# A change to a kernel

A Trainium2 kernel in raw Bass. Each change is traced through the code before it is run; then its result is given, and at the end why.

## The inputs

From the reference program:

~~~python
D_MODEL = 1024
BATCH = 1
SEQ = 512
DEPTH = 2
N_A_LAYERS = DEPTH // 2
N_B_LAYERS = DEPTH - N_A_LAYERS
SSM_EXPAND = 2
D_INNER = SSM_EXPAND * D_MODEL
SSM_HEAD_DIM = 64
SSM_HEADS = D_INNER // SSM_HEAD_DIM
SSM_GROUPS = 4
SSM_STATE = 128
CONV_WIDTH = 4
CHUNK = 256
CONV_DIM = D_INNER + 2 * SSM_GROUPS * SSM_STATE
SSM_IN_DIM = D_INNER + CONV_DIM + SSM_HEADS
MLA_HEADS = 16
QK_NOPE = 64
QK_ROPE = 32
V_HEAD = 64
Q_LORA = 384
KV_LORA = 256
ROPE_BASE = 10000.0
Q_BLOCK = 128
MLA_IN_DIM = Q_LORA + MLA_HEADS * V_HEAD
EPS = 1e-6
DEPTH_2 = 1
GRID_W = 64
CTX_LEN = 256
HEAD_DIM = 128
N_Q_HEADS = 8
N_KV_HEADS = 2
Q_PER_KV = N_Q_HEADS // N_KV_HEADS
ROPE_THETA = 10000.0
GLA_HEADS = 4
GLA_DK = D_MODEL // (2 * GLA_HEADS)
GLA_DV = D_MODEL // GLA_HEADS
GLA_GATE_RANK = 16
GLA_GATE_NORM = 16.0
GLA_CHUNK = 64
D_FF = 4 * D_MODEL
N_CTX_GROUPS = 6
D_IN = int(sum(IN_SIZES))
IN_OFFSETS = tuple(int(o) for o in np.cumsum(IN_SIZES)[:-1])
_drawn_inputs = setup_inputs
def setup_inputs(seed=0):
    out = dict(first_inputs(seed))
    for name, value in second_inputs(seed + 1).items():
        if name != "x":
            out[name + "_2"] = value
    return out
def setup_inputs(seed=0):
    import zlib
    import numpy as np
    out = dict(_drawn_inputs(seed))
    spreads = {}
    factors = {'g_pre': 4.94,
     'ssm_conv_b': 5.26,
     'ssm_g_out': 7.669,
     'kv_g_in': 8.0,
     'kv_g_latent': 8.0,
     'mla_g_q': 8.0,
     'g_final': 5.455,
     'ctx_2': 3.895,
     'c_ctx_2': 3.172,
     'norm1_2': 8.0,
     'q_norm_2': 8.0,
     'k_norm_2': 8.0,
     'w_gk_fwd_2': 5.293,
     'b_gk_fwd_2': 27.152,
     'w_gk_bwd_2': 4.656,
     'b_gk_bwd_2': 24.318,
     'gla_norm_2': 26.761,
     'norm2_2': 17.282,
     'ssm_D': 3.173}
    for name, (base, spread) in spreads.items():
        noise = np.random.default_rng([zlib.crc32(name.encode()), seed]).standard_normal(out[name].shape)
        drawn = base * np.exp(spread * noise) if base else spread * noise
        out[name] = jnp.asarray(drawn.astype(out[name].dtype))
    for name, factor in factors.items():
        out[name] = (out[name] * factor).astype(out[name].dtype)
    return out
~~~

## The kernel

This version passes the check below. Parts that the changes do not touch are left out, as marked.

~~~python
import numpy as np
import concourse.bass as bass
from concourse import mybir
from concourse.alu_op_type import AluOpType as ALU
from contextlib import ExitStack, contextmanager
F32 = mybir.dt.float32
F32R = mybir.dt.float32r
BF16 = mybir.dt.bfloat16
I32 = mybir.dt.int32
U8 = mybir.dt.uint8
ACT = mybir.ActivationFunctionType
AX = mybir.AxisListType
P = 128
T = 512
TT = T // P
D = 1024
DC = D // P
# ... lines 18 to 22 left out
HP = 64
# ... lines 24 to 28 left out
NH = GROUPS * GH
TAPS = 4
MH = 16
NOPE, ROPE, VH = 64, 32, 64
QK = NOPE + ROPE
QL, KVL = 384, 256
QLC, KVC = QL // P, KVL // P
CTX = 256
TA = T + CTX
HD = 128
KVH, QH, QPK = 2, 8, 4
GLH, DK, DV = 4, 128, 256
GATE_NORM = 16.0
LEVELS = (64, 32, 16, 8, 4, 2, 1)
# ... lines 43 to 53 left out
LN_EXP = "natural_log_exp_and_others"
BIG = -1e30
V_CONV = 0
V_QN, V_KN, V_GLAT, V_GQ = 120, 121, 122, 124
V_BADA, V_GPRE, V_GOUT, V_GKV = 128, 176, 192, 208
V_GFIN, V_N1, V_N2, V_C, V_CC = 216, 224, 232, 240, 248
V_BGF, V_BGB, V_GLAN = 256, 260, 264
VCOLS = 266
CCH = 24
TWO_PI_PARTS = (6.28125, float(np.float32(0.0019350051879882812)),
                float(2 * np.pi - 6.28125 - float(np.float32(0.0019350051879882812))))
PI_IN = 3.1415925
ADA = 12
ADA_W = 4
ADA_BLOCKS = ADA // ADA_W
def _unit_table():
# ... lines 70 to 88 left out
    table, first = {}, 0
# ... lines 90 to 93 left out
UNITS, N_UNITS = _unit_table()
# ... lines 95 to 111 left out
class Steps:
    def __init__(self, eng, sem):
        self.eng, self.sem, self.n, self.base = eng, sem, 0, 0
# ... lines 115 to 117 left out
    def wait(self):
        self.eng.wait_ge(self.sem, self.base + self.n)
# ... lines 120 to 125 left out
def _build(nc, ins, out):
    KB = 1024
    ctx = ExitStack()
    with ctx:
        base = -(-nc.sbuf_base // 32) * 32
        SLAB = 205 * KB
        ctx.enter_context(nc.sbuf_tensor("slab", [P, SLAB // 4], F32))
        def at(name, shape, dtype, offset):
# ... lines 134 to 136 left out
        class Region:
            def __init__(self, start, end):
                self.at, self.end = start, end
            def __call__(self, name, shape, dtype=F32):
                size = int(np.prod(shape[1:])) * mybir.dt.size(dtype)
                t = at(name, shape, dtype, self.at)
                self.at += (size + 31) // 32 * 32
                assert self.at <= self.end, (name, self.at, self.end)
                return t
        sems = {}
        def sem(name):
            if name not in sems:
                sems[name] = ctx.enter_context(nc.semaphore(name))
            return sems[name]
        fixed = Region(0, 152 * KB)
        resid = fixed("resid", [P, DC, T])
        ah = fixed("ah", [P, DC, T], F32R)
        al = fixed("al", [P, DC, T], F32R)
# ... lines 155 to 158 left out
        ctx_f = at("ctx_f", [P, DC, CTX], F32, fixed.at - DC * CTX * 4)
        ada_raw = [at(f"ada_raw{k}", [P, 2, ADA_W * P], F32, a)
# ... lines 161 to 173 left out
        ident = fixed("ident", [P, P])
        ones = fixed("ones", [P, P])
        swap = fixed("swap", [P, P])
        ident_b = fixed("ident_b", [P, P], BF16)
        later_b = fixed("later_b", [P, P], BF16)
        earlier_b = fixed("earlier_b", [P, P], BF16)
        level_mask = fixed("level_mask", [P, 2, len(LEVELS), P], U8)
        vec = fixed("vec", [P, 3 * P])
        c_act = fixed("c_act", [P, DC, 2])
# ... lines 183 to 189 left out
        ROPE_AT = slice(NOPE, QK)
        rope_cs = at("rope_cs", [P, 2, T], F32, fixed.at - 2 * GLH * DK * 4)
        small = fixed("small", [P, 2])
        qgain = fixed("qgain", [P, 1])
        ssm_a = fixed("ssm_a", [32, 4])
        dcol = fixed("dcol", [P, NH // 2])
        ps = ctx.enter_context(nc.psum_tensor("ps", [P, 8, T], F32))
        def bank(n, parts=slice(0, P), cols=slice(0, T)):
            return ps[parts, n, cols]
        HEAD_BANKS = ((2, 3), (4, 5))
        ARENA, ARENA_END = 152 * KB, SLAB
        raw_loaded = [sem("raw_loaded0"), sem("raw_loaded1")]
        hi_ready, lo_ready, unit_done = sem("hi_ready"), sem("lo_ready"), sem("unit_done")
        acc_free = [sem("acc_free0"), sem("acc_free1")]
        ada_loaded = [sem(f"ada_loaded{k}") for k in range(3)]
        consts_in, rows_in, tokens_in, ready = sem("consts_in"), sem("rows_in"), sem("tokens_in"), sem("ready")
        stage_done = sem("stage_done")
        norm_sq_ready, norm_sq_used = sem("norm_sq_ready"), sem("norm_sq_used")
        norm_rstd, norm_v_ready, norm_hi = sem("norm_rstd"), sem("norm_v_ready"), sem("norm_hi")
        norm_lo = sem("norm_lo")
# ... lines 210 to 227 left out
        def here(eng):
            eng.sem_inc(sem("waits_ended"), 1)
        def unit(stage, i, n):
            first, per, _, _ = UNITS[stage]
            return first + i * per + n
        def slot(stage, n):
            first, per, trips, _ = UNITS[stage]
            assert trips == 1 or per % 2 == 0
            return (first + n) % 2
        def loads_of(stage, i, n):
            first, per, _, _ = UNITS[stage]
            return 16 * ((first + n) // 2 + 1) + i * (8 * per)
        def following(stage, n, ahead=2):
# ... lines 241 to 314 left out
        r = Region(ARENA, ARENA_END)
        x_tok = r("x_tok", [P, TT, D])
        ctx_tok = r("ctx_tok", [P, CTX // P, D])
        vrows = r("vrows", [P, 3, P])
# ... lines 319 to 329 stand in the diff
        ncum = r("ncum", [P, TT, NH])
# ... lines 331 to 347 left out
        dt_at = r.at
# ... lines 349 to 352 left out
        state = r("state", [P, GH * HP])
        seg = r("seg", [P, 2, 2 * CW])
        carry = r("carry", [P, 2, SSM_CHUNK])
        r2 = Region(b_at + 4 * T * 4, b_at + 8 * T * 4)
        xdt = r2("xdt", [P, TT, GH * HP])
        r2 = Region(b_at + 12 * T * 4, b_at + 16 * T * 4)
# ... lines 359 to 364 stand in the diff
        gates = r("gates", [P, DC, T])
# ... lines 366 to 379 left out
        r2 = Region(raw_at, ARENA_END)
        ckv_raw = r2("ckv_raw", [P, KVC, T])
        cq_raw = r2("cq_raw", [P, QLC, T])
        kr_raw = r2("kr_raw", [P, T])
        def load_unit(sp, stage, i, n):
            s, size = slot(stage, n), UNITS[stage][3][n]
            src = unit_source(stage, i, n)
# ... lines 387 to 401 stand in the diff
            nc.gpsimd.tensor_tensor(flat(wl, s, size), flat(raw, s, size), flat(wh, s, size).bitcast(F32),
                                    ALU.subtract).then_inc(lo_ready, 1)
        def split_high(act, stage, i, n, size=None):
# ... lines 405 to 420 left out
        def accumulate(dst, w_hi, w_lo, x_hi, x_lo, before=None):
            n = len(w_hi)
            for k in range(n):
# ... lines 424 to 427 left out
                ins = nc.tensor.matmul(dst, w_lo[k], x_hi[k], start=False, stop=k == n - 1)
            return ins
        def project(dst, stage, n, x_hi, x_lo, k, m, cols=None, before=None):
# ... lines 431 to 434 left out
        def done(eng, k, count=None, of=None):
            if of is not None:
                eng.wait_ge(of, count)
            eng.sem_inc(stage_done, 1)
            eng.wait_ge(stage_done, 3 * k)
        NORM_BANK = 6
        def norm_pe(pe, name, n=T):
            k, sq, _, c, _ = NORM_AT[name]
            if k:
                pe.wait_ge(norm_rstd, 2 * k - 1)
            for j in range(sq, sq + c):
                pe.wait_ge(norm_sq_ready, j + 1)
                nc.tensor.matmul(bank(NORM_BANK)[:, 0:n], ones[:], norm_sq[:, j % 2, 0:n],
                                 start=j == sq, stop=j == sq + c - 1).then_inc(norm_sq_used, 1)
        def norm_act(act, name, src, width, n=T, after=None):
            k, sq, written, c, _ = NORM_AT[name]
            for j in range(sq, sq + c):
                if j >= 2:
                    act.wait_ge(norm_sq_used, j - 1)
                if after is not None:
                    act.wait_ge(after, j - sq + 1)
                nc.scalar.activation(norm_sq[:, j % 2, 0:n], src(j - sq), ACT.Square).then_inc(norm_sq_ready, 1)
            act.wait_ge(norm_sq_used, sq + c)
            nc.scalar.activation(norm_ln[:, 0:n], bank(NORM_BANK)[:, 0:n], ACT.Ln, bias=EPS,
                                 scale=1.0 / width).then_inc(norm_rstd, 1)
            act.wait_ge(norm_rstd, 2 * k + 1)
            if written:
                act.wait_ge(norm_v_ready, written)
            nc.scalar.activation(rstd[:, 0:n], norm_ln[:, 0:n], ACT.Exp, scale=-0.5).then_inc(norm_rstd, 1)
        def norm_high(act, name, dst, shift=None, n=T, at_=0, count=None):
            written = NORM_AT[name][2] + at_
            for j in range(count or NORM_AT[name][4]):
                act.wait_ge(norm_v_ready, written + j + 1)
                if shift is None:
                    ins = nc.scalar.activation(dst(j), norm_v[:, (written + j) % 3, 0:n], ACT.Copy)
                else:
                    ins = nc.scalar.activation(dst(j), norm_v[:, (written + j) % 3, 0:n], ACT.Identity, bias=shift(j))
                ins.then_inc(norm_hi, 1)
        def norm_dve(dve, name, src, gain, hi, lo, shift=None, n=T, at_=0, count=None):
            k, _, written, _, c = NORM_AT[name]
            written, c = written + at_, count or c
            dve.wait_ge(norm_rstd, 2 * k + 2)
            for j in range(c + 1):
                w = written + j
                if j < c:
                    if w >= 3:
                        dve.wait_ge(norm_hi, w - 2)
                        dve.wait_ge(norm_lo, w - 2)
                    nc.vector.scalar_tensor_tensor(norm_v[:, w % 3, 0:n], src(j), gain(j), rstd[:, 0:n],
                                                   ALU.mult, ALU.mult).then_inc(norm_v_ready, 1)
                if j:
                    dve.wait_ge(norm_v_ready, w)
                    dve.wait_ge(norm_hi, w)
                    nc.vector.scalar_tensor_tensor(lo(j - 1), norm_v[:, (w - 1) % 3, 0:n],
                                                   0.0 if shift is None else shift(j - 1), hi(j - 1).bitcast(F32),
                                                   ALU.add, ALU.subtract).then_inc(norm_lo, 1)
        def norm_chunk(eng, name, at_=0):
            return lambda k: eng.wait_ge(norm_lo, NORM_AT[name][2] + at_ + k + 1)
        def norm_written(eng, name):
            eng.wait_ge(norm_lo, NORM_AT[name][2] + NORM_AT[name][4])
        V = lambda c, n=1: vec[:, c:c + n]
        col = lambda tensor, c: tensor[:, bass.ds(c, 1)].rearrange("p a n -> p (a n)")
        chunk = lambda tensor, off=0: (lambda j: tensor[:, off + j])
        one = lambda name: ins[name]
        row_sources = [("ssm_conv_w", V_CONV), ("ssm_conv_b", V_CONV + TAPS * CCH), ("q_norm_2", V_QN), ("k_norm_2", V_KN),
                       ("kv_g_latent", V_GLAT), ("mla_g_q", V_GQ), ("b_ada_2", V_BADA), ("g_pre", V_GPRE),
                       ("ssm_g_out", V_GOUT), ("kv_g_in", V_GKV), ("g_final", V_GFIN), ("norm1_2", V_N1),
                       ("norm2_2", V_N2), ("c_2", V_C), ("c_ctx_2", V_CC), ("b_gk_fwd_2", V_BGF), ("b_gk_bwd_2", V_BGB),
                       ("gla_norm_2", V_GLAN)]
        def as_rows(ap):
# ... lines 505 to 537 stand in the diff
                    for a in range(2):
                        ins_ = nc.tensor.matmul(bank(5)[:, 2 * (block * ADA_W + j) + a:2 * (block * ADA_W + j) + a + 1],
                                                mod_part[:, block % 2, a, j * P:(j + 1) * P], ones[:, 0:1], start=True, stop=True)
                ins_.then_inc(sem("mod_summed"), 1)
            def projections(stage, i, g):
                for n in range(10):
                    unit_ready(pe, stage, i, n)
                    pe.wait_ge(acc_free[n % 2], i * 9 + (ACC0[stage][n % 2] + n // 2 + 1))
                    project(bank(n % 2), stage, n, chunk(ah), chunk(al), DC, P).then_inc(unit_done, 1)
                    if n in (6, 8):
                        modulation(g, n // 2 - 3)
                    if stage == "ssm_first" and n == 3:
                        pe.wait_ge(sem("cum_ready"), 3)
                        for j, (src, t) in enumerate([(dt_v, t) for t in range(TT)] + [(cum, t) for t in range(TT)] + [(dt_w, t) for t in range(2)]):
                            ins_ = nc.tensor.transpose(bank(4)[:, j * NH:(j + 1) * NH], src[:, t * P:(t + 1) * P], ident[0:NH, 0:NH])
                        ins_.then_inc(sem("dtok_ready"), 1)
            def heads(g):
# ... lines 555 to 595 left out
                def outputs(h):
                    pair, part = h // 2, slice(HP * (h % 2), HP * (h % 2) + HP)
# ... lines 598 to 632 left out
            with trips(pe, GROUPS - 1) as g:
                heads(g)
                projections("ssm", g, g + 1)
                output("ssm", g, g, 10, 5)
            heads(GROUPS - 1)
# ... lines 638 to 658 stand in the diff
            nc.scalar.activation(dt_e[:], dt_e[:], ACT.Exp, scale=-1.0).then_inc(sem("dt_act"), 1)
            act.wait_ge(sem("dt_act"), 2)
            nc.scalar.activation(dt_l[:], dt_e[:], ACT.Ln, bias=1.0).then_inc(sem("dt_act"), 1)
            act.wait_ge(consts_in, N_CONSTS)
            nc.scalar.activation(ssm_a[:, 2:3], ssm_a[:, 1:2], ACT.Exp).then_inc(sem("dt_act"), 1)
            act.wait_ge(sem("cum_ready"), 2)
# ... lines 665 to 670 stand in the diff
                        act.wait_ge(sem("conv_ready"), g * 6 + AHEAD)
# ... lines 672 to 677 stand in the diff
                    nc.scalar.activation(o, o, ACT.Silu).then_inc(sem("x_ready"), 1)
                def gate(c):
                    act.wait_ge(unit_done, unit(stage, i, 6 + c) + 1 + CREDIT)
                    nc.scalar.activation(zs[:, c], bank(c % 2), ACT.Silu).then_inc(acc_free[c % 2], 1)
# ... lines 682 to 696 stand in the diff
                    b0, b1 = HEAD_BANKS[h % 2]
                    for j in range(4):
                        k, cols = j // 2, (slice(0, W0), slice(W0, CW))[j % 2]
                        nc.scalar.activation(seg[:, h % 2, k * CW + cols.start:k * CW + cols.stop], bank((b0, b1)[k])[:, cols],
# ... lines 701 to 706 stand in the diff
                    nc.scalar.activation(norm_sq[:, p % 2], xs[:, p], ACT.Square).then_inc(sem("gsq_ready"), 1)
                act.wait_ge(sem("gsq_used"), g * 4 + 4 + AHEAD)
                nc.scalar.activation(norm_ln[:], bank(4), ACT.Ln, bias=EPS, scale=4.0 / DI).then_inc(sem("grstd"), 1)
                act.wait_ge(sem("grstd"), g * 2 + 1)
                nc.scalar.activation(rstd[:], norm_ln[:], ACT.Exp, scale=-0.5).then_inc(sem("grstd"), 1)
                for p in range(4):
                    act.wait_ge(sem("gv_ready"), g * 4 + p + 1)
# ... lines 714 to 720 stand in the diff
            heads(GROUPS - 1)
            for w in range(4):
                split_ahead(act, "ssm_last", 0, w)
            done(act, 2)
        def dve_start(dve):
            nc.vector.memset(wgk[:], 0.0).then_inc(sem("wgk_zeroed"), 1)
            nc.vector.memset(ones[:], 1.0)
            dve.sem_inc(acc_free[0], 1)
            dve.sem_inc(acc_free[1], 1)
            count_ahead(dve, "dve")
            st = Steps(dve, sem("start_steps"))
            dve.wait_ge(sem("vec_ready"), 1)
            nc.vector.tensor_copy(vec[:, 0:127], bank(7)[:, 0:127])
            nc.vector.tensor_copy(vec[:, P:P + 138], bank(7)[:, P:P + 138]).then_inc(sem("vec_copied"), 1)
            dve.wait_ge(consts_in, N_CONSTS)
            nc.vector.tensor_copy(ident_b[:], ident[:])
            nc.vector.tensor_copy(level_mask[:].rearrange("p a l n -> p (a l n)"), level_rows[:])
            nc.vector.tensor_copy(later_b[:], tables[:, 0])
            nc.vector.tensor_copy(earlier_b[:], tables[:, 1])
# ... lines 740 to 749 stand in the diff
            st.wait()
            MAGIC = 1.5 * 2.0 ** 23
            for k in range(2):
                quarter = 0.25 if k == 0 else 0.0
                dst = turn
                st(nc.vector.tensor_scalar(dst[R], ang[R], 1.0 / (2 * np.pi), quarter, ALU.mult, ALU.add))
                st.wait()
                st(nc.vector.tensor_scalar(dst[R], dst[R], MAGIC, None, ALU.add))
                st.wait()
                st(nc.vector.tensor_scalar(dst[R], dst[R], MAGIC, None, ALU.subtract))
                st.wait()
                o = red2 if k == 0 else red
                part = ang
                for m, c in enumerate(TWO_PI_PARTS):
                    st(nc.vector.scalar_tensor_tensor(o[R], dst[R], -c, part[R], ALU.mult, ALU.add))
                    st.wait()
                    part = o
                if k == 0:
# ... lines 768 to 780 stand in the diff
            nc.vector.tensor_scalar(dt_u[:], bank(0, slice(0, NH)), ssm_a[:, 0:1], None, ALU.add).then_inc(sem("dt_u"), 1)
# ... lines 782 to 784 left out
            st(nc.vector.scalar_tensor_tensor(dt_v[:], dt_u[:], 0.0, dt_l[:], ALU.max, ALU.add))
            st.wait()
            st(nc.vector.tensor_scalar(dt_a[:], dt_v[:], ssm_a[:, 2:3], -1.0, ALU.mult, ALU.mult))
            st.wait()
            for k in range(2):
                c = slice(k * SSM_CHUNK, (k + 1) * SSM_CHUNK)
                nc.vector.tensor_tensor_scan(cum[:, c], ones_row[:], dt_a[:, c], 0.0, ALU.mult, ALU.add).then_inc(sem("cum_ready"), 1)
            dve.wait_ge(sem("cum_ready"), 2)
            st(nc.vector.tensor_copy(cum_b[0:NH], cum[:]))
            st.wait()
            st(nc.vector.tensor_tensor(part_f[:], cum[:], cum_b[0:NH], ALU.subtract))
            st.wait()
            st(nc.vector.tensor_copy(part_b[:], part_f[:]))
            st.wait()
            st(nc.vector.tensor_copy(cum_b[NH:2 * NH], part_b[:]))
            st(nc.vector.tensor_tensor(part_f[:], part_f[:], part_b[:], ALU.subtract))
            st.wait()
# ... lines 802 to 805 left out
            st.wait()
# ... lines 807 to 812 left out
            nc.vector.tensor_scalar(flat3(ncum), bank(4)[:, w:2 * w], -1.0, None, ALU.mult).then_inc(sem("dtok_copied"), 1)
            nc.vector.tensor_copy(flat3(wtok), bank(4)[:, 2 * w:2 * w + 2 * NH]).then_inc(sem("dtok_copied"), 1)
            st(nc.vector.memset(conv_in[:, :, 0:PAD], 0.0))
            st.wait()
            def convolution(stage, i, g):
                taps = vec[:, V_CONV:V_CONV + (TAPS + 1) * CCH].rearrange("p (t c) -> p c t", c=CCH)
                for dst, src in ((conv_g[:, 0:4], taps[:, bass.ds(g * 4, 4)]), (conv_g[:, 4:5], taps[:, bass.ds(g + 16, 1)]),
                                 (conv_g[:, 5:6], taps[:, bass.ds(g + 20, 1)]), (gout_g[:], vec[:, bass.ds(g * 4 + V_GOUT, 4)]),
                                 (dcol_g[:], dcol[:, bass.ds(g * 4, 4)]), (dtok_g[:], dtok[:, :, bass.ds(g * GH, GH)]),
                                 (ncum_g[:], ncum[:, :, bass.ds(g * GH, GH)]), (wtok_g[:], wtok[:, :, bass.ds(g * GH, GH)])):
                    st(nc.vector.tensor_copy(dst, src))
                st.wait()
                nc.vector.tensor_copy(head_b[:], rows_b[:, bass.ds(g * GH, GH)].unsqueeze(2).broadcast_to([3 * NH, GH, P])).then_inc(sem("heads_in"), 1)
                def modulate(m):
                    block, pair = divmod(m, DC // 2)
                    dve.wait_ge(ada_loaded[m % 3], g * (16 * ADA // 3) + 16 * (m // 3 + 1))
                    if block == 2 and pair == 0:
                        dve.wait_ge(sem("mod_summed"), g * ADA_BLOCKS + 1)
                    elif pair:
                        dve.wait_ge(sem("ada_used"), g * ADA + m)
                    for k in range(2):
                        if k:
                            st.wait()
                        for a in range(2):
                            o, w, scale = mod_part[:, block % 2, a], ada_raw[m % 3][:, k], c_act[:, 2 * pair + k, a:a + 1]
                            if pair + k == 0:
                                ins_ = nc.vector.tensor_scalar(o, w, scale, None, ALU.mult)
                            else:
                                ins_ = nc.vector.scalar_tensor_tensor(o, w, scale, o, ALU.mult, ALU.add)
                            if k + a < 2:
                                st(ins_)
                    ins_.then_inc(sem("ada_used"), 1)
# ... lines 845 to 850 stand in the diff
                    st(nc.vector.tensor_scalar(o, conv_in[:, n, PAD:PAD + T], conv_g[:, n, PAD:PAD + 1],
                                               conv_g[:, n, TAPS:TAPS + 1], ALU.mult, ALU.add))
                    for k in range(PAD):
                        st.wait()
                        ins_ = nc.vector.scalar_tensor_tensor(o, conv_in[:, n, k:k + T], conv_g[:, n, k:k + 1], o, ALU.mult, ALU.add)
                        if k + 1 < PAD:
# ... lines 857 to 864 stand in the diff
                bias = vec[:, bass.ds(g * ADA + V_BADA, ADA)].unsqueeze(2).broadcast_to([P, ADA, 2])
                nc.vector.tensor_tensor(mod[:, bass.ds(g * ADA, ADA)], bank(5)[:, 0:2 * ADA].rearrange("p (c a) -> p c a", a=2),
                                        bias, ALU.add).then_inc(sem("mod_taken"), 1)
            def heads(g):
                split = lambda ap: ap.rearrange("p (h d) -> p h d", d=HP)
                spread = lambda ap: ap.unsqueeze(2).broadcast_to([P, GH, HP])
# ... lines 871 to 884 left out
                def take(pair):
                    dve.wait_ge(sem("y_ready"), g * GH + 2 * pair + 2 + AHEAD)
                    nc.vector.scalar_tensor_tensor(xs[:, pair], xs[:, pair], dcol_g[:, pair:pair + 1], bank(6 + pair % 2),
                                                   ALU.mult, ALU.add).then_inc(sem("y_taken"), 1)
# ... lines 889 to 899 left out
                for p in range(5):
# ... lines 901 to 906 left out
                    if p:
                        dve.wait_ge(sem("ghi_ready"), g * 4 + p)
                        nc.vector.tensor_tensor(bl[:, p - 1], norm_v[:, (p - 1) % 3], bh[:, p - 1].bitcast(F32),
                                                ALU.subtract).then_inc(sem("glo_ready"), 1)
                dve.wait_ge(sem("glo_ready"), g * 4 + 4)
            def output(stage, i, n0):
                for w in range(4):
                    dve.wait_ge(unit_done, unit(stage, i, n0 + w) + 1 + CREDIT)
                    for c in range(2):
# ... lines 916 to 921 stand in the diff
                convolution("ssm", g, g + 1)
                output("ssm", g, 10)
                take_modulation(g + 1)
            st.leave(GROUPS - 1)
            heads(GROUPS - 1)
# ... lines 927 to 931 left out
            st.wait()
# ... lines 933 to 936 left out
        def pe_mla(pe):
# ... lines 938 to 948 left out
            def project_head(h, s):
                first = isinstance(h, int) and h == 0
                unit_ready(pe, "mla_heads", h, 0)
                pe.wait_ge(acc_free[0], h + (ACC0["mla_heads"][0] + 1))
                project(bank(0), "mla_heads", 0, chunk(bh), chunk(bl), KVC, P,
                        before=norm_chunk(pe, "ckv") if first else None).then_inc(unit_done, 1)
                unit_ready(pe, "mla_heads", h, 1)
                pe.wait_ge(acc_free[1], h + (ACC0["mla_heads"][1] + 1))
                project(bank(1, slice(0, QK)), "mla_heads", 1, chunk(bh, KVC), chunk(bl, KVC), QLC, QK,
                        before=norm_chunk(pe, "cq") if first else None).then_inc(unit_done, 1)
# ... lines 959 to 993 left out
            def outputs(h, pair, s):
# ... lines 995 to 997 left out
                part = slice(VH * s, VH * s + VH)
# ... lines 999 to 1162 left out
            def gate(pair):
                dve.wait_ge(sem("o_ready"), pair * 2 + 2 + AHEAD)
                dve.wait_ge(sem("o_high"), pair + AHEAD)
                nc.vector.tensor_tensor(norm_v[:, 0], bank(5), col(gates, pair), ALU.mult).then_inc(sem("o_taken"), 1)
# ... lines 1167 to 1229 left out
        before = r("before", [P, 2, TT, P + 1])
# ... lines 1231 to 1238 left out
        r2 = Region(norm_v_at, norm_v_at + 3 * T * 4)
        gate_l = r2("gate_l", [P, TA])
        gate_u = r2("gate_u", [P, TA])
        r2 = Region(norm_v_at, norm_v_at + 3 * T * 4)
        dist = r2("dist", [P, 2, T])
        q_hat = r2("q_hat", [P, T])
        r2 = Region(gos_at, gos_at + 2 * T * 4)
# ... lines 1246 to 1828 left out
        def pe_end(pe):
# ... lines 1830 to 1838 left out
            def block(i):
                def hidden(k):
                    pe.wait_ge(sem("hid_low"), i * DC + k + 1 + AHEAD)
                for n in range(2 * DC):
# ... lines 1843 to 1845 left out
                    ready = {0: norm_chunk(pe, "norm2"), DC: hidden}.get(n)
# ... lines 1847 to 1887 left out
        def dve_end(dve):
# ... lines 1889 to 1892 left out
            with trips(dve, UNITS["out"][2]) as i:
# ... lines 1894 to 1897 left out
                for n in range(2):
                    dve.wait_ge(unit_done, i * 2 + (unit("out", 0, n) + 1 + CREDIT))
                    o = col(resid, i * 2 + n)
                    nc.vector.scalar_tensor_tensor(o, bank(n), gate_pair[:, n:n + 1], o, ALU.mult, ALU.add).then_inc(acc_free[n], 1)
# ... lines 1902 to 1906 left out
            def block(i):
                for n in range(DC + 1):
# ... lines 1909 to 1917 left out
                    if n:
                        dve.wait_ge(sem("hid_high"), i * DC + n)
                        nc.vector.tensor_tensor(bl[:, n - 1], norm_v[:, (n - 1) % 2], bh[:, n - 1].bitcast(F32), ALU.subtract).then_inc(sem("hid_low"), 1)
                for c in range(DC):
                    dve.wait_ge(unit_done, i * 16 + (unit("mlp", 0, DC + c) + 1 + CREDIT))
                    nc.vector.scalar_tensor_tensor(resid[:, c], bank(c % 2), mod[:, 5 * DC + c, 0:1], resid[:, c], ALU.mult,
                                                   ALU.add).then_inc(acc_free[c % 2], 1)
# ... lines 1925 to 1929 left out
        def sp_end(sp):
            for t in range(TT):
                sp.wait_ge(sem("out_copied"), 2 * t + 2)
                sp.dma_start(out[0, t * P:(t + 1) * P, :], o_tok[:, t]).then_inc(stored, 16)
            sp.wait_ge(stored, 16 * TT)
# ... lines 1935 to 1944 stand in the diff
            sp.dma_start(axsin[:], ins["k_axsin"]).then_inc(consts_in, 16)
            sp.dma_start(small[:], ins["k_small"]).then_inc(consts_in, 16)
            sp.dma_start(level_rows[:], ins["k_levels"]).then_inc(consts_in, 16)
            sp.dma_start(ssm_a[:, 0:1], ins["ssm_dt_bias"].rearrange("a h -> h a"), allow_slow_non_contiguous=True).then_inc(consts_in, 16)
            sp.dma_start(ssm_a[:, 1:2], ins["ssm_A_log"].rearrange("a h -> h a"), allow_slow_non_contiguous=True).then_inc(consts_in, 16)
            sp.dma_start(d_all[:], ins["ssm_D"].broadcast_to([P, NH])).then_inc(consts_in, 16)
            sp.wait_ge(sem("wgk_zeroed"), 1)
# ... lines 1952 to 1967 stand in the diff
            pool.sem_inc(lo_ready, CREDIT)
# ... lines 1969 to 2017 left out
def constants():
    i = np.arange(P)
    ident = np.eye(P, dtype=np.float32)
# ... lines 2021 to 2026 left out
    half = HD // 2
# ... lines 2028 to 2032 left out
    small = np.zeros((P, 2), np.float32)
# ... lines 2034 to 2049 left out
def kernel(**inputs):
# ... lines 2051 to 2055 left out
    ins = {name: nc.dram_tensor(name, a.shape, mybir.dt.from_np(a.dtype), kind="ExternalInput").ap()
# ... lines 2057 to 2061 left out
~~~

## The check

Each version is built for the chip and then run in the instruction-level simulator with its race detector on. The run must end, and the outputs must be finite and agree with the reference within bounds. A version can fail by a data race, a semaphore race, a deadlock, NaN or inf, wrong values, a read of memory that it has not written, or a refusal by the build. The simulator fills memory that was never written with NaN and refuses most reads of bytes that still belong to an earlier tile. The race detector takes semaphore waits and drains, with what follows from them, as order. Queue order serves between TensorE's matmuls and transposes, except in the row-tile case below; on another engine it does not order a compute instruction's write after an earlier compute instruction's read, whatever the distance. It also counts as data races, when nothing orders them, two engines on one PSUM bank and 32-partition quadrant, reads included; two matmuls from different row tiles of one tiling mode into one bank and quadrant; and two Pool instructions in which different Q7 cores both read or both write the same 16 partitions, the cores being counted from each operand's start partition. A wait on an engine's compute instruction covers its earlier compute instructions. Most reads of SBUF or PSUM bytes last written under another tensor's name are refused, padding included.

## Change 1, to the kernel above

~~~diff
--- before.py
+++ after.py
@@ -202,7 +202,7 @@
         hi_ready, lo_ready, unit_done = sem("hi_ready"), sem("lo_ready"), sem("unit_done")
         acc_free = [sem("acc_free0"), sem("acc_free1")]
         ada_loaded = [sem(f"ada_loaded{k}") for k in range(3)]
-        consts_in, rows_in, tokens_in, ready = sem("consts_in"), sem("rows_in"), sem("tokens_in"), sem("ready")
+        consts_in, rows_in, tokens_in, ready = sem("consts_in"), sem("rows_in"), [sem("tokens_in0"), sem("tokens_in1")], sem("ready")
         stage_done = sem("stage_done")
         norm_sq_ready, norm_sq_used = sem("norm_sq_ready"), sem("norm_sq_used")
         norm_rstd, norm_v_ready, norm_hi = sem("norm_rstd"), sem("norm_v_ready"), sem("norm_hi")
@@ -319,11 +319,7 @@
         tables = r("tables", [P, 2, P])
         d_all = r("d_all", [P, NH])
         level_rows = r("level_rows", [P, 2 * len(LEVELS) * P])
-        pos_i = r("pos_i", [P, T], I32)
-        ang = r("ang", [P, T])
-        turn = r("turn", [P, T])
-        red = r("red", [P, T])
-        red2 = r("red2", [P, T])
+        start_end = r.at
         r = Region(ARENA, ARENA_END)
         cum = r("cum", [32, T])
         dtok = r("dtok", [P, TT, NH])
@@ -359,6 +355,10 @@
         xw = r2("xw", [P, 2, GH * HP])
         r2 = Region(dt_at, ARENA_END)
         dt_u, dt_e, dt_l, dt_v, dt_a, dt_w, dt_t = (r2(f"dt_{k}", [32, T]) for k in "uelvawt")
+        assert dt_at >= start_end
+        r2 = Region(dt_at, ARENA_END)
+        pos_i = r2("pos_i", [P, T], I32)
+        ang, turn, red, red2 = (r2(name, [P, T]) for name in ("ang", "turn", "red", "red2"))
         r2 = Region(norm_v_at, norm_v_at + 3 * T * 4)
         part_f, part_b, ones_row = r2("part_f", [32, T]), r2("part_b", [32, T], BF16), r2("ones_row", [32, SSM_CHUNK])
         r = Region(ARENA, ARENA_END)
@@ -387,15 +387,13 @@
             sp.wait_ge(lo_ready, unit(stage, i, n) - 1 + CREDIT)
             here(sp)
             sp.dma_start(flat(raw, s, size, src.shape[1]), src).then_inc(raw_loaded[s], 16)
-        def load_ada(sp, g, m):
+        def load_ada(act, g, m):
             block, pair = divmod(m, DC // 2)
             if not (isinstance(g, int) and m < 3):
-                sp.wait_ge(sem("ada_used"), g * ADA + m - 2)
-            here(sp)
+                act.wait_ge(sem("ada_used"), g * ADA + m - 2)
+                here(act)
             src = ada[:, 2 * pair:2 * pair + 2, bass.ds(g * (ADA * P) + block * (ADA_W * P), ADA_W * P)]
-            sp.dma_start(ada_raw[m % 3][:], src).then_inc(ada_loaded[m % 3], 16)
-        def ada_after(n):
-            return {0: (0, 1), 1: (2,), 4: (3,), 5: (4,), 6: (5,), 7: (6, 7), 8: (8, 9), 9: (10, 11)}.get(n, ())
+            act.dma_start(ada_raw[m % 3][:], src).then_inc(ada_loaded[m % 3], 16)
         def split_low(pool, stage, i, n):
             s, size = slot(stage, n), UNITS[stage][3][n]
             pool.wait_ge(hi_ready, unit(stage, i, n) + 1)
@@ -505,33 +503,38 @@
             names = "abcd"[:len(ap.shape)]
             v = ap.rearrange(" ".join(names) + " -> (" + " ".join(names) + ")") if len(ap.shape) > 1 else ap
             return v.rearrange("(r p) -> r p", p=P)
-        N_ROWS, N_CONSTS = 16 * len(row_sources), 16 * 13
+        N_ROWS, N_CONSTS = 16 * len(row_sources), 16 * 10
+        CTX_BANKS = (1, 2, 3, 5)
         def pe_start(pe):
             pe.sem_inc(unit_done, CREDIT)
             count_ahead(pe, "pe")
-            pe.wait_ge(rows_in, N_ROWS)
-            pe.wait_ge(consts_in, N_CONSTS)
-            for t, rows in enumerate((127, 128, 10)):
-                ins_ = nc.tensor.transpose(bank(7)[:, t * P:t * P + rows], vrows[0:rows, t, :], ident[0:rows, 0:rows])
-            ins_.then_inc(sem("vec_ready"), 1)
-            pe.wait_ge(tokens_in, 32)
+            pe.wait_ge(sem("ident_in"), 16)
             for c in range(DC):
+                if c % (DC // 2) == 0:
+                    pe.wait_ge(tokens_in[c // (DC // 2)], 16)
                 if c >= 2:
                     pe.wait_ge(sem("x_copied"), c - 1)
                 for t in range(TT):
                     ins_ = nc.tensor.transpose(bank(3 + c % 2)[:, t * P:(t + 1) * P], x_tok[:, t, c * P:(c + 1) * P], ident[:])
                 ins_.then_inc(sem("x_turned"), 1)
+            pe.wait_ge(rows_in, N_ROWS)
+            for t, rows in enumerate((127, 128, 10)):
+                ins_ = nc.tensor.transpose(bank(7)[:, t * P:t * P + rows], vrows[0:rows, t, :], ident[0:rows, 0:rows])
+            ins_.then_inc(sem("vec_ready"), 1)
+            pe.wait_ge(sem("vec_copied"), 1)
+            norm_pe(pe, "pre")
+            pe.wait_ge(sem("ctx_in"), 16)
+            pe.wait_ge(sem("x_copied"), DC)
             for c in range(DC):
-                if c >= 2:
-                    pe.wait_ge(sem("ctx_copied"), c - 1)
                 for t in range(CTX // P):
-                    ins_ = nc.tensor.transpose(bank(5 + c % 2)[:, t * P:(t + 1) * P], ctx_tok[:, t, c * P:(c + 1) * P], ident[:])
-                ins_.then_inc(sem("ctx_turned"), 1)
-        def pe_mamba(pe):
-            norm_pe(pe, "pre")
+                    ins_ = nc.tensor.transpose(bank(CTX_BANKS[c // 2])[:, c % 2 * CTX + t * P:c % 2 * CTX + (t + 1) * P],
+                                               ctx_tok[:, t, c * P:(c + 1) * P], ident[:])
+                if c % 2:
+                    ins_.then_inc(sem("ctx_turned"), 1)
             unit_ready(pe, "dt", 0, 0)
             pe.wait_ge(acc_free[0], 1 + ACC0["dt"][0])
             project(bank(0, slice(0, NH)), "dt", 0, chunk(ah), chunk(al), DC, NH, before=norm_chunk(pe, "pre")).then_inc(unit_done, 1)
+        def pe_mamba(pe):
             def modulation(g, block):
                 pe.wait_ge(sem("ada_used"), g * ADA + (DC // 2) * (block + 1))
                 for j in range(ADA_W):
@@ -546,7 +549,7 @@
                     project(bank(n % 2), stage, n, chunk(ah), chunk(al), DC, P).then_inc(unit_done, 1)
                     if n in (6, 8):
                         modulation(g, n // 2 - 3)
-                    if stage == "ssm_first" and n == 3:
+                    if stage == "ssm_first" and n == 1:
                         pe.wait_ge(sem("cum_ready"), 3)
                         for j, (src, t) in enumerate([(dt_v, t) for t in range(TT)] + [(cum, t) for t in range(TT)] + [(dt_w, t) for t in range(2)]):
                             ins_ = nc.tensor.transpose(bank(4)[:, j * NH:(j + 1) * NH], src[:, t * P:(t + 1) * P], ident[0:NH, 0:NH])
@@ -638,21 +641,18 @@
             output("ssm_last", 0, GROUPS - 1, 0, 0)
         def act_start(act):
             count_ahead(act, "act")
+            nc.scalar.preload_act_table_set(LN_EXP)
             for c in range(DC):
                 act.wait_ge(sem("x_turned"), c + 1)
                 nc.scalar.activation(resid[:, c], bank(3 + c % 2), ACT.Copy).then_inc(sem("x_copied"), 1)
+            for m in range(3):
+                load_ada(act, 0, m)
+            norm_act(act, "pre", chunk(resid), D, after=sem("x_copied"))
             split_high(act, "dt", 0, 0)
+            norm_high(act, "pre", chunk(ah))
             split_high(act, "ssm_first", 0, 0)
-            act.wait_ge(sem("vec_copied"), 1)
-            nc.scalar.activation(c_act[:], vec[:, V_C:V_C + 2 * DC].rearrange("p (a k) -> p k a", a=2), ACT.Silu).then_inc(sem("c_act"), 1)
-            for k in range(2):
-                act.wait_ge(sem("turned"), k + 1)
-                nc.scalar.activation(rope_cs[ROPE_AT, k], (red2, red)[k][ROPE_AT], ACT.Sin).then_inc(sem("sines"), 1)
-            done(act, 1, 2, sem("sines"))
+            done(act, 1, DC, norm_hi)
         def act_mamba(act):
-            nc.scalar.preload_act_table_set(LN_EXP)
-            norm_act(act, "pre", chunk(resid), D)
-            norm_high(act, "pre", chunk(ah))
             act.wait_ge(sem("dt_u"), 1)
             nc.scalar.activation(dt_e[:], dt_u[:], ACT.Abs).then_inc(sem("dt_act"), 1)
             act.wait_ge(sem("dt_act"), 1)
@@ -665,6 +665,8 @@
             nc.scalar.activation(dt_t[:, 0:SSM_CHUNK], cum[:, 0:SSM_CHUNK], ACT.Exp, scale=-1.0,
                                  bias=cum[:, SSM_CHUNK - 1:SSM_CHUNK]).then_inc(sem("dt_act"), 1)
             split_ahead(act, "dt", 0, 0)
+            act.wait_ge(sem("vec_copied"), 1)
+            nc.scalar.activation(c_act[:], vec[:, V_C:V_C + 2 * DC].rearrange("p (a k) -> p k a", a=2), ACT.Silu).then_inc(sem("c_act"), 1)
             def projections(stage, i, g):
                 for n in range(6):
                     if n == 0 and not isinstance(g, int):
@@ -672,6 +674,12 @@
                     act.wait_ge(unit_done, unit(stage, i, n) + 1 + CREDIT)
                     nc.scalar.activation(conv_in[:, n, PAD:PAD + T], bank(n % 2), ACT.Copy).then_inc(acc_free[n % 2], 1)
                     split_ahead(act, stage, i, n)
+                    for m in ({5: (3, 4)} if stage == "ssm_first" else {0: (3, 4), 2: (5,), 3: (6,), 4: (7,)}).get(n, ()):
+                        load_ada(act, g, m)
+                if stage == "ssm_first":
+                    for k in range(2):
+                        act.wait_ge(sem("turned"), k + 1)
+                        nc.scalar.activation(rope_cs[ROPE_AT, k], (red2, red)[k][ROPE_AT], ACT.Sin).then_inc(sem("sines"), 1)
                 def silu(n):
                     act.wait_ge(sem("conv_ready"), g * 6 + n + 1 + AHEAD)
                     o = (xs[:, n] if n < 4 else (bt, ct)[n - 4][:])
@@ -680,17 +688,14 @@
                     act.wait_ge(unit_done, unit(stage, i, 6 + c) + 1 + CREDIT)
                     nc.scalar.activation(zs[:, c], bank(c % 2), ACT.Silu).then_inc(acc_free[c % 2], 1)
                     split_ahead(act, stage, i, 6 + c)
-                silu(0)
-                gate(0)
-                silu(1)
-                silu(2)
-                gate(1)
-                silu(3)
-                silu(4)
-                gate(2)
-                silu(5)
-                gate(3)
-            def heads(g):
+                first = stage == "ssm_first"
+                for step, n, m_first, m in ((silu, 0, (), ()), (gate, 0, (), (8,)), (silu, 1, (5,), ()), (silu, 2, (6,), ()),
+                                            (gate, 1, (), (9,)), (silu, 3, (7,), ()), (silu, 4, (8,), ()), (gate, 2, (), ()),
+                                            (silu, 5, (9,), (10, 11)), (gate, 3, (10, 11), ())):
+                    step(n)
+                    for load in m_first if first else m:
+                        load_ada(act, g, load)
+            def heads(g, following_ada=False):
                 for h in range(GH):
                     act.wait_ge(sem("sums_ready"), g * GH + h + 1)
                     act.wait_ge(sem("y_ready"), g * GH + max(h - 1, 0) + AHEAD)
@@ -701,6 +706,8 @@
                                              ACT.Exp, bias=ncum_g[:, j, h:h + 1])
                     nc.scalar.activation(carry[:, h % 2].rearrange("p (k n) -> p k n", n=P), ps[:, b0:b1 + 1, CW:T],
                                          ACT.Exp).then_inc(sem("seg_ready"), 1)
+                    if following_ada and h in (3, 4, 5):
+                        load_ada(act, g + 1, h - 3)
                 for p in range(4):
                     act.wait_ge(sem("gated"), g * 4 + p + 1)
                     act.wait_ge(sem("gsq_used"), g * 4 + max(p - 1, 0) + AHEAD)
@@ -714,7 +721,7 @@
                     nc.scalar.activation(bh[:, p], norm_v[:, p % 3], ACT.Copy).then_inc(sem("ghi_ready"), 1)
             projections("ssm_first", 0, 0)
             with trips(act, GROUPS - 1) as g:
-                heads(g)
+                heads(g, following_ada=True)
                 projections("ssm", g, g + 1)
                 for w in range(4):
                     split_ahead(act, "ssm", g, 10 + w)
@@ -729,21 +736,8 @@
             dve.sem_inc(acc_free[1], 1)
             count_ahead(dve, "dve")
             st = Steps(dve, sem("start_steps"))
-            dve.wait_ge(sem("vec_ready"), 1)
-            nc.vector.tensor_copy(vec[:, 0:127], bank(7)[:, 0:127])
-            nc.vector.tensor_copy(vec[:, P:P + 138], bank(7)[:, P:P + 138]).then_inc(sem("vec_copied"), 1)
-            dve.wait_ge(consts_in, N_CONSTS)
-            nc.vector.tensor_copy(ident_b[:], ident[:])
-            nc.vector.tensor_copy(level_mask[:].rearrange("p a l n -> p (a l n)"), level_rows[:])
-            nc.vector.tensor_copy(later_b[:], tables[:, 0])
-            nc.vector.tensor_copy(earlier_b[:], tables[:, 1])
-            for two in range(2):
-                half = slice(two * HP, (two + 1) * HP)
-                st(nc.vector.tensor_copy(dcol[half], d_all[half].rearrange("p (c two) -> p two c", two=2)[:, two]))
-            for c in range(DC):
-                dve.wait_ge(sem("ctx_turned"), c + 1)
-                nc.vector.tensor_copy(ctx_f[:, c], bank(5 + c % 2)[:, 0:CTX]).then_inc(sem("ctx_copied"), 1)
             R = ROPE_AT
+            dve.wait_ge(sem("angle_in"), 32)
             st(nc.vector.tensor_copy(ang[R], pos_i[R]))
             st.wait()
             st(nc.vector.tensor_scalar(ang[R], ang[R], small[R, 0:1], None, ALU.mult))
@@ -768,13 +762,26 @@
                     st(nc.vector.tensor_scalar(o[R], o[R], float(np.float32(np.pi / 2)), None, ALU.add))
                     st.wait()
                 nc.vector.tensor_scalar(o[R], o[R], PI_IN, -PI_IN, ALU.min, ALU.max).then_inc(sem("turned"), 1)
-            dve.wait_ge(sem("sines"), 2)
-            st(nc.vector.tensor_scalar(rope_cs[R, 1], rope_cs[R, 1], small[R, 1:2], None, ALU.mult))
+            dve.wait_ge(sem("vec_ready"), 1)
+            nc.vector.tensor_copy(vec[:, 0:127], bank(7)[:, 0:127])
+            nc.vector.tensor_copy(vec[:, P:P + 138], bank(7)[:, P:P + 138]).then_inc(sem("vec_copied"), 1)
+            dve.wait_ge(consts_in, N_CONSTS)
+            nc.vector.tensor_copy(ident_b[:], ident[:])
+            nc.vector.tensor_copy(level_mask[:].rearrange("p a l n -> p (a l n)"), level_rows[:])
+            nc.vector.tensor_copy(later_b[:], tables[:, 0])
+            nc.vector.tensor_copy(earlier_b[:], tables[:, 1])
+            for two in range(2):
+                half = slice(two * HP, (two + 1) * HP)
+                st(nc.vector.tensor_copy(dcol[half], d_all[half].rearrange("p (c two) -> p two c", two=2)[:, two]))
+            norm_dve(dve, "pre", chunk(resid), lambda j: V(V_GPRE + j), chunk(ah), chunk(al))
+            for c in range(0, DC, 2):
+                dve.wait_ge(sem("ctx_turned"), c // 2 + 1)
+                nc.vector.tensor_copy(ctx_f[:, c:c + 2].rearrange("p c t -> p (c t)"), bank(CTX_BANKS[c // 2])).then_inc(sem("ctx_copied"), 1)
             st.wait()
-            done(dve, 1)
+            norm_written(dve, "pre")
+            done(dve, 1, DC // 2, sem("ctx_copied"))
         def dve_mamba(dve):
             st = Steps(dve, sem("mamba_steps"))
-            norm_dve(dve, "pre", chunk(resid), lambda j: V(V_GPRE + j), chunk(ah), chunk(al))
             norm_written(dve, "pre")
             st(nc.vector.memset(ones_row[:], 1.0))
             dve.wait_ge(unit_done, unit("dt", 0, 0) + 1 + CREDIT)
@@ -845,6 +852,7 @@
                 if stage == "ssm_first":
                     dve.wait_ge(sem("c_act"), 1)
                 modulate(0)
+                modulate(1)
                 for n in range(6):
                     o = xs[:, n] if n < 4 else (bt, ct)[n - 4][:]
                     dve.wait_ge(acc_free[n % 2], i * 9 + (1 + ACC0[stage][n % 2] + n // 2 + 1))
@@ -857,8 +865,8 @@
                             st(ins_)
                     ins_.then_inc(sem("conv_ready"), 1)
                     if n < 5:
-                        modulate(n + 1)
-                for m in range(6, ADA):
+                        modulate(n + 2)
+                for m in range(7, ADA):
                     modulate(m)
             def take_modulation(g):
                 dve.wait_ge(sem("mod_summed"), g * ADA_BLOCKS + ADA_BLOCKS)
@@ -916,6 +924,8 @@
                         nc.vector.tensor_tensor(resid[:, 2 * w + c], resid[:, 2 * w + c], bank(c), ALU.add).then_inc(acc_free[c], 1)
             convolution("ssm_first", 0, 0)
             take_modulation(0)
+            dve.wait_ge(sem("sines"), 2)
+            st(nc.vector.tensor_scalar(rope_cs[ROPE_AT, 1], rope_cs[ROPE_AT, 1], small[ROPE_AT, 1:2], None, ALU.mult))
             with trips(dve, GROUPS - 1) as g:
                 st.enter(g, 62)
                 heads(g)
@@ -1935,15 +1945,20 @@
         block = ctx.enter_context(nc.Block())
         @block.sync
         def _(sp):
+            sp.dma_start(ident[:], ins["k_ident"]).then_inc(sem("ident_in"), 16)
+            for k in range(2):
+                half = slice(k * (D // 2), (k + 1) * (D // 2))
+                sp.dma_start(x_tok[:, :, half], ins["x"][0].rearrange("(t p) d -> p t d", p=P)[:, :, half]).then_inc(tokens_in[k], 16)
+            sp.dma_start(small[:], ins["k_small"]).then_inc(sem("angle_in"), 16)
+            sp.dma_start(pos_i[ROPE_AT, :], ins["positions"].broadcast_to([ROPE, T])).then_inc(sem("angle_in"), 16)
             for name, col in row_sources:
                 v = as_rows(ins[name])
                 sp.dma_start(vrows[col % P:col % P + v.shape[0], col // P, :], v).then_inc(rows_in, 16)
-            sp.dma_start(ident[:], ins["k_ident"]).then_inc(consts_in, 16)
+            sp.dma_start(ctx_tok[:], ins["ctx_2"][0].rearrange("(t p) d -> p t d", p=P)).then_inc(sem("ctx_in"), 16)
             sp.dma_start(tables[:], ins["k_masks"]).then_inc(consts_in, 16)
             sp.dma_start(swap[:], ins["k_swap"]).then_inc(consts_in, 16)
             sp.dma_start(axcos[:], ins["k_axcos"]).then_inc(consts_in, 16)
             sp.dma_start(axsin[:], ins["k_axsin"]).then_inc(consts_in, 16)
-            sp.dma_start(small[:], ins["k_small"]).then_inc(consts_in, 16)
             sp.dma_start(level_rows[:], ins["k_levels"]).then_inc(consts_in, 16)
             sp.dma_start(ssm_a[:, 0:1], ins["ssm_dt_bias"].rearrange("a h -> h a"), allow_slow_non_contiguous=True).then_inc(consts_in, 16)
             sp.dma_start(ssm_a[:, 1:2], ins["ssm_A_log"].rearrange("a h -> h a"), allow_slow_non_contiguous=True).then_inc(consts_in, 16)
@@ -1951,17 +1966,11 @@
             sp.wait_ge(sem("wgk_zeroed"), 1)
             sp.dma_start(wgk[0:16, 0, :], ins["w_gk_fwd_2"][0]).then_inc(consts_in, 16)
             sp.dma_start(wgk[16:32, 1, :], ins["w_gk_bwd_2"][0]).then_inc(consts_in, 16)
-            sp.dma_start(pos_i[ROPE_AT, :], ins["positions"].broadcast_to([ROPE, T])).then_inc(consts_in, 16)
-            sp.dma_start(x_tok[:], ins["x"][0].rearrange("(t p) d -> p t d", p=P)).then_inc(tokens_in, 16)
-            sp.dma_start(ctx_tok[:], ins["ctx_2"][0].rearrange("(t p) d -> p t d", p=P)).then_inc(tokens_in, 16)
             for stage in UNITS:
                 _, per, n_trips, _ = UNITS[stage]
                 with trips(sp, n_trips) as i:
                     for n in range(per):
                         load_unit(sp, stage, i, n)
-                        if stage in ("ssm_first", "ssm"):
-                            for m in ada_after(n):
-                                load_ada(sp, 0 if stage == "ssm_first" else i + 1, m)
             sp_end(sp)
         @block.gpsimd
         def _(pool):
~~~

### Trace

1. Hunks in order.
- `tokens_in` becomes two semaphores.
- `pos_i`, `ang`, `turn`, `red`, `red2` leave the start region and go to `Region(dt_at, ARENA_END)`, with an assert on `start_end`.
- `load_ada` moves from SP to ACT; `ada_after` goes.
- `N_CONSTS` goes from 13 to 10 DMAs. `pe_start` is reordered: x, rows, norm, ctx into banks 1, 2, 3, 5, then the dt projection.
- The dt transposes move from n == 3 to n == 1 (bank 4).
- `act_start` takes in the norm and three ada loads; c_act and the sines move into the mamba stage; ada loads spread over the steps and heads.
- `dve_start` is reordered; one more `modulate` runs ahead; the sine sign multiply follows `take_modulation(0)`.
- The SP load order changes.

2. Counts. The old `consts_in` list is ident, tables, swap, axcos, axsin, small, levels, two `ssm_a`, `d_all`, two `wgk`, `pos_i`: 13. Without ident, small and pos_i there are 10, matching `16 * 10`. `angle_in` gets 32 and is awaited at 32, so no partial fill of a shared semaphore is trusted. Each `tokens_in[k]` gets 16; `c % 4 == 0` picks index 0 at c=0 and 1 at c=4, and columns 0..511 hold c=0..3. Closed.

3. Does PE still see its constants? PE no longer waits `consts_in`, yet `swap` is loaded for later use. PE waits `norm_lo` through `norm_chunk(pe, "pre")`; DVE issues those after `dve.wait_ge(consts_in, N_CONSTS)`, so the order carries over. `ones` is covered by `vec_copied`. DVE's read of `ident` follows `vec_ready`, which PE raises after `ident_in`. `small` and `pos_i` are covered by `angle_in`. Closed.

4. Start PSUM. x uses banks 3 and 4, with `x_copied >= c - 1` before reuse. Context chunk pairs fill columns 0..511 of one bank: c=0,1 bank 1; c=2,3 bank 2; c=4,5 bank 3; c=6,7 bank 5. Bank 3 was read by ACT, closed by `pe.wait_ge(sem("x_copied"), DC)`. Norm uses bank 6, vec bank 7. `ctx_turned` rises on odd c to 4, and DVE waits 1..4; `ctx_copied` ends at 4, as `done(dve, 1, DC // 2, ...)` asks.

5. May ssm_first n=1 overwrite bank 1 while DVE copies the context from it? Its own `acc_free[1]` could be the initial credit. PE first does n=0 in bank 0, which holds the dt result until DVE takes it in `dve_mamba`, after `done(dve, 1, ..., ctx_copied)`. The releasing increment is in left-out lines, but n=0 must follow that read for the accumulator count to be sound. No fault is shown.

6. Start deadlock. DVE does the angles with only `angle_in`, then `vec_ready`. PE does x, vec, then waits `vec_copied`, then norm sums. ACT copies x, raises `norm_sq_ready`, and waits `norm_sq_used`. DVE's norm waits `norm_rstd >= 2`; ACT's `norm_high` follows. PE finishes the context without needing ah. ACT issues `split_high(act, "dt", 0, 0)` before `norm_high`, so the dt weights do not depend on `norm_high`. ACT's `done` wants `norm_hi` 8. No cycle.

7. ada ring. Load m reuses slot m%3 and waits `g*12 + m - 2`, the completed use of m-3. m=3, g=0: 1. m=0, g=1: 10, so use 9 is done. m=11, g=3: 45, so use 8 is done. Only the integer g=0, m<3 case skips the wait, on fresh slots.

8. Can ACT block on DVE while DVE needs ACT? ssm_first: DVE does modulates 0, 1 (slots loaded; c_act precedes ACT's projections), so `ada_used` reaches 2. After n=5, loads 3, 4 want 1, 2. After silu(1), load 5 wants 3: modulate 2 follows conv 0. Load 6 wants 4: modulate 3 follows conv 1. gate(1) needs PE past modulation(0), which wants 4. Loads 7, 8, 9 want 5, 6, 7, from modulates 4, 5, 6 after conv 2, 3, 4, each already loaded. gate(3) needs PE's `ada_used >= 8`, modulate 7, loaded. Load 11 wants 9, modulate 8, which waits `mod_summed` 1, already raised by PE at n=6. It closes.

9. Loop trips: in `heads(g, following_ada=True)` loads 0..2 want (g+1)*12-2, -1, 0; DVE's previous convolution is over. After n=0, loads 3, 4 want modulates 0, 1, neither tied to a later ACT step. n=2 load 5 wants modulate 2 (conv 0, fed by copy n=0); n=3 load 6, conv 1; n=4 load 7, conv 2; then 8 wants modulate 5 after conv 3, 9 wants 6 after conv 4, 10 and 11 want 7 and 8. The last group sets no following loads. Closed.

10. Step counts. `modulate` adds 3 to `st` each, still 12 per trip, so `st.enter(g, 62)` holds; the extra `st` for the sine lies before the loop. `modulate(1)` reads `mod_part` after `ada_used >= g*12+1`.

11. dt transposes at n=1: PE waits `cum_ready` 3. ACT reaches its `dt_t` exp before its projections, and unit 2 is split just after it, so nothing needs a later PE unit. Bank 4 was drained by `x_copied`.

12. Relocated angle tensors. dt_u.. start at the same `dt_at`, but they are [32, T], partitions 0..31, while every angle access is on `ROPE_AT`, 64..95. The bytes are disjoint, so neither race nor foreign name. Space: 5 x 2048 = 10240 bytes, within the 14336 that the seven dt tensors already take there. The start tensors printed end at 34432 bytes into the arena; whether `dt_at` reaches that depends on left-out lines.

13. Who overwrites `red`, `red2` before the Sin? `state`, `seg`, `carry` follow `dt_at`. ACT writes `seg` in heads(0), and queue order alone would not cover its own Sin reads. gate(0), after the Sins, raises `acc_free[0]`; PE's n=8 waits it, and PE's sums precede `sums_ready`, which ACT waits. Ordered. DVE's heads writes follow `dve.wait_ge(sem("sines"), 2)`. Four more lines after `dt_at` are left out; a tensor there written in the first convolution would race, but nothing printed shows one.

14. Handing the start arena over: x_tok reads close through `x_copied`, context reads through `ctx_copied`, vrows through `vec_copied`, and DVE's own `level_rows` and `tables` reads by its wait on its later copies. `part_f` over `norm_v` follows `norm_hi` and `norm_lo`. ada DMAs from ACT are plain copies, which the Trainium skill's DMA page allows from that queue.

15. Forecast. No printed line gives a fault. The riskiest access is the late Sin read of `red` beside mamba-stage writes, closed for `seg` by gate(0)'s `acc_free` and for DVE by `sines`. The remainder is the left-out layout behind `dt_at`. A pass is expected, with a data race as the main alternative.

Verdict before the run: it passes the check (chance of passing: 77 in 100).

### Result

The version passed the check.

## Why change 1 passed

A near version failed with a semaphore race:

~~~text
SemaphoreRace: PE (I-1288) waits for semaphore $112 tokens_in >= 16, which can be met by SP (I-200) (incremented it to 16) and also by SP (I-201) (incremented it to 32): on hardware the wait may pass after either.
~~~

From that version to this one (the hunks that bear on the fault; 9 others are left out):

~~~diff
--- before.py
+++ after.py
@@ -203,5 +203,5 @@
         acc_free = [sem("acc_free0"), sem("acc_free1")]
         ada_loaded = [sem(f"ada_loaded{k}") for k in range(3)]
-        consts_in, rows_in, tokens_in, ready = sem("consts_in"), sem("rows_in"), sem("tokens_in"), sem("ready")
+        consts_in, rows_in, tokens_in, ready = sem("consts_in"), sem("rows_in"), [sem("tokens_in0"), sem("tokens_in1")], sem("ready")
         stage_done = sem("stage_done")
         norm_sq_ready, norm_sq_used = sem("norm_sq_ready"), sem("norm_sq_used")
@@ -511,5 +511,6 @@
             pe.wait_ge(sem("ident_in"), 16)
             for c in range(DC):
-                pe.wait_ge(tokens_in, 16 if c < DC // 2 else 32)
+                if c % (DC // 2) == 0:
+                    pe.wait_ge(tokens_in[c // (DC // 2)], 16)
                 if c >= 2:
                     pe.wait_ge(sem("x_copied"), c - 1)
@@ -1952,6 +1947,9 @@
         def _(sp):
             sp.dma_start(ident[:], ins["k_ident"]).then_inc(sem("ident_in"), 16)
-            for half in (slice(0, D // 2), slice(D // 2, D)):
-                sp.dma_start(x_tok[:, :, half], ins["x"][0].rearrange("(t p) d -> p t d", p=P)[:, :, half]).then_inc(tokens_in, 16)
+            for k in range(2):
+                half = slice(k * (D // 2), (k + 1) * (D // 2))
+                sp.dma_start(x_tok[:, :, half], ins["x"][0].rearrange("(t p) d -> p t d", p=P)[:, :, half]).then_inc(tokens_in[k], 16)
+            sp.dma_start(small[:], ins["k_small"]).then_inc(sem("angle_in"), 16)
+            sp.dma_start(pos_i[ROPE_AT, :], ins["positions"].broadcast_to([ROPE, T])).then_inc(sem("angle_in"), 16)
             for name, col in row_sources:
                 v = as_rows(ins[name])
~~~

The easiest place to break is the split load of `x_tok`. Two DMAs now fill it, and PE must start transposing after the first half only. Each half has its own semaphore, `tokens_in[k]`. PE waits `pe.wait_ge(tokens_in[c // (DC // 2)], 16)` at c = 0 and c = 4, so each wait asks for the full count of exactly one DMA.

The near version put both halves on one `tokens_in` and waited `16 if c < DC // 2 else 32`. Its message names that wait: `tokens_in >= 16` "can be met by SP (I-200)" and "also by SP (I-201)". The rule comes from the message and from the Trainium skill's DMA page: two DMAs in flight on one semaphore can together fill the lower count, because their engines finish independently. An intermediate count does not show which bytes landed.

`angle_in` and `consts_in` are awaited only in full: `angle_in` at 32 for two DMAs, and `consts_in` at `16 * 10` for ten. Against the kernel above, moving `ident`, `small` and `pos_i` out of `consts_in` accounts for the drop from 13 to 10. The near version's `consts_in` count is not printed.

The trace in hindsight. The forecast was right. Step 2 decided it: one 16-count semaphore per half, and full totals for `angle_in` and `consts_in`. The recount agrees: 13 to 10 constant DMAs, context banks 1, 2, 3, 5 with four increments, 3 `st` increments per `modulate`, 34432 bytes of start tensors, and 10240 against 14336 bytes behind `dt_at`.

Steps 5, 11, 12 and 13 rested partly on left-out lines: the release of bank 0 after dt, the third `cum_ready`, the value of `dt_at`, and the tensors after it. The pass settles these for the checker: `assert dt_at >= start_end` held, and no race on `red` or `red2` was reported. It settles nothing about the chip.

To carry over. When one load is split so that a consumer can start on the first part, check that each DMA whose arrival is awaited separately has its own semaphore, unless the increments that a wait does not count are ordered after that wait or after the increments it counts. Without that order, a shared one is sound only when every wait asks for the total of all DMAs in flight on it.
